# A change to a kernel

A Trainium2 kernel in Tile. Each change is traced through the code before it is run; then its result is given, and at the end why.

## The inputs

From the reference program:

~~~python
D_MODEL = 1024
BATCH = 1
SEQ = 128
DEPTH = 2
DEC_BATCH = 1
DEC_SEQ = 512
PAST_LEN = 128
GRID_W = 64
HEAD_DIM = 64
NA_HEADS = 4
NA_WIN_R = 8
NA_WIN_C = 16
MLA_HEADS = 4
MLA_NOPE = 64
MLA_ROPE = 32
MLA_V = 64
MLA_Q_RANK = 192
MLA_KV_RANK = 128
SWA_HEADS = 4
SWA_KV_HEADS = 2
SWA_WINDOW = 128
SWA_BLOCK = 128
POOL_WINDOWS = (2, 4, 8, 16)
POOL_GROUP = 64
N_POOL = len(POOL_WINDOWS)
POOL_WIDTH = N_POOL * POOL_GROUP
BRANCH_W = 256
N_BRANCH = 4
D_FF = 2752
CONV_W = 3
Q_BLOCK = 128
ROPE_BASE = 10000.0
EPS = 1e-6
NEG_INF = -1e30
ATT_SCALE = HEAD_DIM ** -0.5
MLA_SCALE = (MLA_NOPE + MLA_ROPE) ** -0.5
IN_A = 3 * NA_HEADS * HEAD_DIM
IN_B = MLA_Q_RANK + MLA_KV_RANK + MLA_ROPE
IN_C = (SWA_HEADS + 2 * SWA_KV_HEADS) * HEAD_DIM
IN_D = POOL_WIDTH
IN_DIM = IN_A + IN_B + IN_C + IN_D
kernel_name = 'hybrid_diffusion_prefix_trunk_step'
~~~

The reference program's inputs, by name, type and shape:

~~~text
x_prompt: float32 [1, 128, 1024]
x_sample: float32 [1, 512, 1024]
cache_na_k: float32 [1, 2, 128, 4, 64]
cache_na_v: float32 [1, 2, 128, 4, 64]
cache_mla_ckv: float32 [1, 2, 128, 128]
cache_mla_krope: float32 [1, 2, 128, 32]
cache_swa_k: float32 [1, 2, 128, 2, 64]
cache_swa_v: float32 [1, 2, 128, 2, 64]
c: float32 [1, 1024]
c_ctx: float32 [1024]
w_mod: float32 [2, 1024, 6144]
b_mod: float32 [2, 6144]
g_attn_pre: float32 [2, 1024]
g_attn_post: float32 [2, 1024]
g_ffn_pre: float32 [2, 1024]
g_ffn_post: float32 [2, 1024]
w_in: float32 [2, 1024, 1888]
w_gate: float32 [2, 1024, 4096]
b_gate: float32 [2, 4096]
na_rpb: float32 [2, 4, 15, 31]
mla_q_norm: float32 [2, 192]
mla_w_uq: float32 [2, 192, 384]
mla_kv_norm: float32 [2, 128]
mla_w_ukv: float32 [2, 128, 512]
swa_sink: float32 [2, 4]
pool_w: float32 [2, 4, 64, 64]
pool_scale: float32 [2, 256]
w_branch: float32 [2, 4, 256, 1024]
w_out: float32 [2, 1024, 1024]
ffn_w_up: float32 [2, 1024, 5504]
ffn_conv: float32 [2, 3, 5504]
ffn_w_down: float32 [2, 2752, 1024]
~~~

## The kernel

This version passes the check below. Parts that the changes do not touch are left out, as marked.

~~~python
import numpy as np
import concourse.bacc as bacc
import concourse.bass as bass
import concourse.tile as tile
from concourse import mybir
from concourse.bass_utils import run_bass_kernel_spmd
F32 = mybir.dt.float32
F32R = mybir.dt.float32r
AF = mybir.ActivationFunctionType
ALU = mybir.AluOpType
PSUM = bass.MemoryType.PSUM
DRAM = bass.MemoryType.DRAM
AX = mybir.AxisListType.X
D = 1024
# ... lines 15 to 17 left out
TOK = 640
# ... lines 19 to 21 left out
MLA_SCALE = 96.0 ** -0.5
# ... lines 23 to 33 left out
C_ID, C_J, C_COSC, C_SINC, C_COSB, C_SINB, C_WIN, C_TP, C_TN, C_COR, C_INV = np.cumsum(
    [0, 128, 128, 256, 256, 128, 128, 64, 128, 128, 32]).tolist()
C_N = C_INV + 2
def constants():
# ... lines 38 to 42 left out
    def rope(half, pos):
        inv = f(10000.0) ** (-np.arange(half, dtype=f) / f(half))
        ang = pos.astype(f)[:, None] * inv.astype(f)[None, :]
        return np.cos(ang).astype(f), np.sin(ang).astype(f)
    t = np.arange(512)
    for half, c0, s0 in ((16, C_COSC, C_SINC), (8, C_COSB, C_SINB)):
        cr, sr = rope(half, t // 64)
        cc, sc = rope(half, t % 64)
        cos = np.concatenate([cr, cr, cc, cc], 1)
        sin = np.concatenate([-sr, sr, -sc, sc], 1)
        w = 4 * half
        for tab, o in ((cos, c0), (sin, s0)):
# ... lines 55 to 58 left out
    out[:, C_WIN:C_WIN + 64] = np.where((w >= start) & (w < start + 16), 0.0, NEG)
    i, j = p[:, None], p[None, :]
    out[:, C_TP:C_TP + 128] = np.where(j >= i, 0.0, NEG)
    out[:, C_TN:C_TN + 128] = np.where(j <= i, 0.0, NEG)
    for tile_i in range(2):
        for g in range(2):
            win = (2, 4, 8, 16)[tile_i * 2 + g]
            rows = slice(64 * g, 64 * g + 64)
# ... lines 67 to 76 left out
class Kernel:
    def __init__(self, nc, tc, i, o, cst, depth=DEPTH):
        self.nc, self.tc, self.i, self.o, self.depth = nc, tc, i, o, depth
        self.cst_dram = cst
        self.uid = 0
    def pool(self, name, bufs=1, space=None, side=None):
# ... lines 83 to 87 left out
        return self.tc.tile_pool(name=name, bufs=bufs, reuse_waits="tile", **kw)
    def t(self, pool, shape, tag, dt=F32, bufs=None):
        self.uid += 1
        kw = {} if bufs is None else {'bufs': bufs}
        return pool.tile(list(shape), dt, tag=tag, name=f"{tag}_{self.uid}", **kw)
    def ps(self, tag):
        return self.t(self.psp, [128, 512], tag, bufs=PSB[tag])
    def unit(self, src, a, b):
        nc = self.nc
        n = a * b
# ... lines 98 to 104 stand in the diff
    def split(self, hi, lo, src, scale=None):
        nc = self.nc
        if scale is None:
            nc.scalar.copy(hi, src)
            nc.vector.tensor_tensor(out=lo, in0=src, in1=hi.bitcast(F32), op=ALU.subtract)
        else:
            nc.scalar.mul(hi, src, scale)
            nc.vector.scalar_tensor_tensor(out=lo, in0=src, scalar=scale, in1=hi.bitcast(F32),
                                           op0=ALU.mult, op1=ALU.subtract)
    def row(self, n):
        return self.t(self.st, [128, 128], "row", bufs=1)[:n]
    def transpose(self, out, in_, ident):
        self.nc.tensor.transpose(out, in_, ident)
    def run(self):
        nc, tc = self.nc, self.tc
        from contextlib import ExitStack
        with ExitStack() as es:
            es.enter_context(nc.allow_low_precision("operands split exactly into two float32r parts"))
            self.psp = es.enter_context(self.pool("psum", space=PSUM))
            self.cp = es.enter_context(self.pool("const"))
            self.st = es.enter_context(self.pool("stat"))
# ... lines 126 to 129 left out
            self.cst = self.t(self.cp, [128, C_N], "cst")
            nc.scalar.dma_start(out=self.cst, in_=self.cst_dram)
            self.ident = self.cst[:, C_ID:C_ID + 128]
            self.J = self.cst[:, C_J:C_J + 128]
# ... lines 134 to 136 left out
            self.xin.append(self.i['x_prompt'][0])
            self.hT = self.t(self.hp, [128, 2, KT, TOK], "hT", F32R)
            self.acc = self.t(self.hp, [128, KT * TOK], "acc")
# ... lines 140 to 144 left out
            with self.pool("start", bufs=8) as sp:
# ... lines 146 to 149 left out
                for t in range(NT):
                    if t:
                        nc.sync.dma_start(out=x[:, t, :], in_=self.xin[t])
                    junk = self.t(self.hp, [128, 2, 1280], "yx", bufs=2)[:, 0, :D]
# ... lines 154 to 165 left out
        nc.scalar.activation(th, rows, AF.Tanh, scale=0.5)
        nc.vector.scalar_tensor_tensor(out=th, in0=th, scalar=1.0, in1=rows, op0=ALU.add, op1=ALU.mult)
        ps = self.ps("tr")
        self.transpose(ps[:, :16], th, self.ident[:16, :16])
        self.sc = self.t(self.cp, [128, KT, 2], "silu_c")
        nc.vector.tensor_scalar(self.sc, ps[:, :16].rearrange("p (s k) -> p k s", s=2), 0.5, None,
                                op0=ALU.mult)
    def params(self, l):
        nc, i = self.nc, self.i
        L = {'l': l}
# ... lines 176 to 185 left out
        ps = self.ps("tr")
# ... lines 187 to 196 left out
        sink = self.t(self.cp, [128, 4], f"sink{l}")
# ... lines 198 to 219 left out
            ps = self.ps("tr")
# ... lines 221 to 223 left out
    def mod_units(self, l, start=None):
        nc, i = self.nc, self.i
        L = self.lay[l]
        for b in range(3):
            ps = self.ps("py")
            for k in range(KT):
                w = self.t(self.wp if start is None or b else start, [128, 2048], "w")
                nc.sync.dma_start(out=w, in_=i['w_mod'][l, 128 * k:128 * k + 128, b * 2048:b * 2048 + 2048])
                for g in range(4):
                    nc.tensor.matmul(ps[32 * g:32 * g + 2, :], lhsT=self.sc[:, k, :],
                                     rhs=w[:, 512 * g:512 * g + 512], start=k == 0, stop=k == KT - 1,
                                     tile_position=(0, 32 * g))
# ... lines 236 to 238 left out
    def mod_rows(self, l, b, ps, start):
        nc = self.nc
        L = self.lay[l]
# ... lines 242 to 254 left out
        tr = self.ps("tr")
        for k in range(4):
            self.transpose(tr[:, 128 * k:128 * k + 128], rows[:, 128 * k:128 * k + 128], self.ident)
        tv = tr.rearrange("p (b g r) -> p g b r", b=4, g=4)
# ... lines 259 to 268 left out
    def mod_gate(self, l, half):
        nc, i = self.nc, self.i
        L = self.lay[l]
# ... lines 272 to 275 left out
        bias = i['b_mod'][l, (3 * half + 2) * D:(3 * half + 3) * D].rearrange("(k p) -> k p", p=128)
# ... lines 277 to 292 left out
        nc.scalar.activation(junk, xt, AF.Square, accum_out=ss)
        r = self.rstd(ss, D)
        nc.vector.tensor_scalar(y, xt, r, None, op0=ALU.mult)
    def modulate(self, t, y, f, L, half):
# ... lines 297 to 300 left out
        for q in range(2):
            ps = self.ps("tr")
            pv = ps.rearrange("p (k n) -> p k n", k=4)
# ... lines 304 to 327 left out
    def nat(self, ps, t, units, n, c0=0):
# ... lines 329 to 348 left out
    def sweep(self, weights_outer, parts, offs):
# ... lines 350 to 357 left out
        if weights_outer:
            pss = [self.ps("mm" if t < 3 else "sc") for t in range(NT)]
# ... lines 360 to 365 left out
                ps = self.ps("mm")
# ... lines 367 to 369 left out
    def win(self, l, c0, n, a):
        src = self.i['w_in'][l, :, c0:c0 + n].rearrange("(k p) n -> p k n", p=128)
        return [self.unit(src[:, a * u:a * u + a, :], a, n) for u in range(KT // a)]
    def attention_phase(self, l, mod, units):
        nc, i, tc = self.nc, self.i, self.tc
        L = self.lay[l]
# ... lines 376 to 378 left out
        with self.pool("att_r", side="right") as ap:
            self.ap, self.lp = ap, lp
            C = self.proj_c(l, units)
            yD = self.mixer_d(l)
            A = self.proj_a(l)
# ... lines 384 to 388 left out
            with tc.issue_after(self.anchor):
                self.taps(l)
                if l + 1 < self.depth:
                    self.lay.append(self.params(l + 1))
            left.__exit__(None, None, None)
            self.gates(l, 0, yA, mod, (0, 0, 0, 0, 0, 1, 2, 2))
            left = self.pool("out_l", side="left")
            lp = left.__enter__()
            self.mT = self.t(lp, [128, 2, KT, TOK], "mT", F32R)
            self.gates(l, 1, yB, mod, (2, 2, 2, 2, 1, 1, 1, 0), last=True)
            if l == 0:
                for half in range(2):
                    self.mod_gate(l, half)
        with self.pool("out_r", side="right") as rp:
# ... lines 403 to 409 stand in the diff
        return x.rearrange("p (b a d) -> p a b d", a=2, b=2)
    def rope(self, out, x, heads, half, t, cos0, sin0, paired=False):
        nc = self.nc
        w = 4 * half
        cos = self.cst[:, cos0 + t * w:cos0 + t * w + w].unsqueeze(1)
        tmp = self.stage()[:, :heads * w]
        if paired:
            o3, t3 = self.pair_order(out), tmp.rearrange("p (a b d) -> p a b d", a=2, b=2)
            x3 = x.rearrange("p (a b d) -> p a b d", a=2, b=2)
            cos = cos.unsqueeze(1).to_broadcast([128, 2, 2, w])
        else:
            o3, t3, x3 = [v.rearrange("p (h d) -> p h d", d=w) for v in (out, tmp, x)]
            cos = cos.to_broadcast([128, heads, w])
        nc.vector.tensor_tensor(out=o3, in0=x3, in1=cos, op=ALU.mult)
        sin = self.cst[:, sin0 + t * w:sin0 + t * w + w].rearrange("p (a b d) -> p a b d", a=2, b=2)
        t4 = tmp.rearrange("p (h a b d) -> p h a b d", a=2, b=2, d=half)
        x4 = x.rearrange("p (h a b d) -> p h a b d", a=2, b=2, d=half)
        for b in range(2):
            nc.vector.tensor_tensor(out=t4[:, :, :, b, :], in0=x4[:, :, :, 1 - b, :],
                                    in1=sin[:, :, b, :].unsqueeze(1).to_broadcast([128, heads, 2, half]), op=ALU.mult)
        nc.vector.tensor_tensor(out=o3, in0=o3, in1=t3, op=ALU.add)
    def units_c(self, l):
        return self.win(l, NC0, 256, 4), self.win(l, NC0 + 256, 256, 4)
    def proj_c(self, l, units):
        nc, i, lp = self.nc, self.i, self.lp
        q_u, kv_u = units
        B = self.t(lp, [128, 3328], "cb")
        qT = B[:, 0:1280].rearrange("p (a n) -> p a n", a=2)
        kT = B[:, 1280:2176]
        v = B[:, 2176:2944].rearrange("p (k n) -> p k n", k=6)
        ck = self.stage()
        nc.scalar.dma_start(out=ck[:, :128], in_=i['cache_swa_k'][0, l].rearrange("t h d -> t (h d)"))
        nc.scalar.dma_start(out=v[:, 0, :], in_=i['cache_swa_v'][0, l].rearrange("t h d -> t (h d)"))
        for t in range(NT):
            pq, pk = self.ps("mm"), self.ps("mm")
            self.nat(pq[:, :256], t, q_u, 256)
            self.nat(pk[:, :256], t, kv_u, 256)
            s = self.stage()
            if t < 4:
                self.rope(s[:, :256], pq[:, :256], 4, 16, t, C_COSC, C_SINC, paired=True)
                self.rope(s[:, 256:384], pk[:, :128], 2, 16, t, C_COSC, C_SINC)
            else:
                nc.scalar.copy(self.pair_order(s[:, :256]), pq[:, :256].rearrange("p (a b d) -> p a b d", a=2, b=2))
                nc.vector.tensor_copy(s[:, 256:384], pk[:, :128])
            nc.scalar.copy(v[:, 1 + t, :], pk[:, 128:256])
            tr = self.ps("tr")
            tv = tr.rearrange("p (k n) -> p k n", k=4)
            for k in range(3):
                self.transpose(tv[:, k, :], s[:, 128 * k:128 * k + 128], self.ident)
            nc.vector.tensor_scalar(qT[:, :, 128 * t:128 * t + 128], tv[:, 0:2, :], 0.125, None, op0=ALU.mult)
            o = 128 + 128 * t if t < 4 else 768
            nc.scalar.copy(kT[:, o:o + 128], tv[:, 2, :])
            if t == 4:
                nc.scalar.dma_start(out=self.o[6][0, l].rearrange("t h d -> t (h d)"), in_=s[:, 256:384])
                nc.scalar.dma_start(out=self.o[7][0, l].rearrange("t h d -> t (h d)"), in_=v[:, 5, :])
        tr = self.ps("tr")
        self.transpose(tr[:, :128], ck[:, :128], self.ident)
        self.anchor = nc.scalar.copy(kT[:, 0:128], tr[:, :128]).ins
        nc.vector.tensor_copy(kT[:, 640:768], tr[:, :128])
        return qT, kT, v
    def proj_a(self, l):
        nc, i, lp = self.nc, self.i, self.lp
        S = self.t(lp, [128, 17 * 256], "slab", bufs=2)
        qT = S[:, 0:1280].rearrange("p (a n) -> p a n", a=2)
        kT = S[:, 1280:2816].rearrange("p (a n) -> p a n", a=2)
# ... lines 475 to 477 left out
        ck = self.stage()
        nc.scalar.dma_start(out=ck[:, :256], in_=i['cache_na_k'][0, l].rearrange("t h d -> t (h d)"))
        nc.scalar.dma_start(out=v[:, 5, :], in_=i['cache_na_v'][0, l].rearrange("t h d -> t (h d)"))
        for t in range(NT):
            pv = self.ps("mm")
            self.nat(pv[:, :256], t, v_u, 256)
            nc.scalar.copy(v[:, t, :], pv[:, :256])
        nc.scalar.dma_start(out=self.o[3][0, l].rearrange("t h d -> t (h d)"), in_=v[:, 4, :])
        for t in range(NT):
            pq = self.ps("mm")
            self.nat(pq[:, :256], t, q_u, 256)
            s = self.stage()
            nc.scalar.copy(s[:, :256], pq[:, :256])
            tr = self.ps("tr")
            tv = tr.rearrange("p (k n) -> p k n", k=4)
            for k in range(2):
                self.transpose(tv[:, k, :], s[:, 128 * k:128 * k + 128], self.J if t < 4 else self.ident)
            nc.vector.tensor_scalar(qT[:, :, 128 * t:128 * t + 128], tv[:, 0:2, :], 0.125, None, op0=ALU.mult)
        for m in range(2):
            u = self.win(l, 256 + 128 * m, 128, 8)[0]
            for o, n in CH:
                pk = self.ps("mm")
                self.tposed(pk[:, :n], u, (o, n))
                nc.scalar.copy(kT[:, m, o:o + n], pk[:, :n])
        tr = self.ps("tr")
# ... lines 503 to 510 left out
    def mixer_d(self, l):
        nc, i, lp = self.nc, self.i, self.lp
        L = self.lay[l]
        S = self.t(lp, [128, 17 * 256], "slab", bufs=2)
# ... lines 515 to 524 left out
        for m in range(2):
# ... lines 526 to 529 left out
            pk = self.ps("mm")
            self.tposed(pk[:, :384], u, CH[0])
            nc.scalar.copy(x[:, 8:392], pk[:, :384])
            pk = self.ps("mm")
            self.tposed(pk[:, :256], u, CH[1])
            nc.scalar.copy(x[:, 392:520], pk[:, :128])
            nc.scalar.copy(x[:, 528:656], pk[:, 128:256])
            def add(out, a, j0, j1, dm, dpl, p0=0):
                nc.vector.tensor_tensor(out=out[p0:, j0:j1], in0=a[p0:, j0 - dm:j1 - dm],
                                        in1=a[p0:, j0 + dpl:j1 + dpl], op=ALU.add)
            if m == 0:
                add(sa, x, 1, 664, 1, 0)
                add(sb, sa, 2, 663, 1, 1, 64)
                nc.scalar.copy(sb[0:64, 8:656], sa[0:64, 8:656])
                s = sb
            else:
                add(sa, x, 1, 664, 1, 0)
                add(sb, sa, 2, 663, 1, 1)
                add(sa, sb, 4, 661, 2, 2)
                add(sb, sa, 8, 657, 4, 4, 64)
                nc.scalar.copy(sb[0:64, 8:656], sa[0:64, 8:656])
                s = sb
            for o, st, k in ((8, 520, 0), (512, 136, 8)):
                for e in range(2):
                    v = s[:, o + st * e:o + st * e + 8]
                    nc.vector.tensor_tensor(out=v, in0=v, in1=self.cst[:, C_COR + 16 * m + k:C_COR + 16 * m + k + 8],
                                            op=ALU.mult)
            nc.vector.scalar_tensor_tensor(out=dl[m], in0=s[:, 8:656], scalar=self.cst[:, C_INV + m:C_INV + m + 1],
                                           in1=x[:, 8:656], op0=ALU.mult, op1=ALU.subtract)
            sc = L['pscale'][:, m:m + 1]
            for o, n, d0 in ((0, 512, 0), (512, 128, 520)):
                pk = self.ps("sc")
                nc.tensor.matmul(pk[:, :n], lhsT=pw[:, m, :], rhs=dl[m][:, d0:d0 + n], start=True, stop=True)
                nc.scalar.activation(y[:, 0, m, o:o + n], pk[:, :n], AF.Copy, scale=sc)
# ... lines 564 to 602 stand in the diff
        nm, den = self.stat(nh, "nm"), self.stat(nh, "den")
        for g in groups:
            sc = self.ps("sc").rearrange("p (h n) -> p h n", h=4)
            for j, h in enumerate(g):
                sv[h] = sc[:, j, :]
                nc.tensor.matmul(sv[h], lhsT=q_of(h), rhs=k_of(h), start=True, stop=True)
            nc.vector.tensor_reduce(nm[:, g[0]:g[-1] + 1:max(1, g[-1] - g[0])], sc[:, :len(g), :], axis=AX, op=ALU.max,
                                    negate=sink is None)
        if sink is not None:
            nc.vector.tensor_tensor(out=nm, in0=nm, in1=sink, op=ALU.max)
# ... lines 613 to 634 stand in the diff
        nc.vector.tensor_tensor(out=e, in0=sink, in1=nm, op=ALU.add)
        nc.scalar.activation(e, e, AF.Exp)
        nc.vector.tensor_tensor(out=den, in0=den, in1=e, op=ALU.add)
    def att_c(self, l, C):
        nc = self.nc
        qT, kT, v = C
        L = self.lay[l]
        sink = L['sink']
        y = self.new_y()
# ... lines 644 to 676 stand in the diff
        nc.gpsimd.memset(z, 0.0)
        nc.scalar.dma_start(out=z[:, 48:79], in_=i['na_rpb'][l].rearrange("h r c -> (h r) c"))
# ... lines 679 to 693 stand in the diff
        qT, kT, v = A
        with self.tc.issue_after(self.anchor):
            zd = self.bias_tables(l)
# ... lines 697 to 735 stand in the diff
        L = self.lay[l]
        B = self.t(lp, [128, 3328], "cb")
        cqT = B[:96, 0:1280].rearrange("p (a n) -> p a n", a=2)
        ckT = B[:, 1280:2048]
        krT = B[96:128, 0:768]
        wq = B[:96, 2048:2816].rearrange("p (a n) -> p a n", a=2)
        wkv = B[:, 2816:3328]
        nc.scalar.dma_start(out=wq, in_=i['mla_w_uq'][l].rearrange("(a p) n -> p a n", p=96))
        for q in range(2):
# ... lines 745 to 750 left out
        for t in range(NT + 1):
            s = self.stage()
            ss = self.stat(2, "ss2")
            junk = self.t(self.ap, [128, TOK], "P", bufs=2)
            if t < NT:
                pb = self.ps("mm")
                self.nat(pb[:, :352], t, units, 352)
                src = pb
                nc.scalar.activation(junk[:, :192], pb[:, :192], AF.Square, scale=192.0 ** -0.5, accum_out=ss[:, 0:1])
            else:
                src = self.t(self.ap, [128, TOK], "P", bufs=2)
                nc.scalar.dma_start(out=src[:, 192:320], in_=i['cache_mla_ckv'][0, l])
                nc.scalar.dma_start(out=src[:, 320:352], in_=i['cache_mla_krope'][0, l])
                nc.gpsimd.memset(ss[:, 0:1], 1.0)
            nc.scalar.activation(junk[:, 192:320], src[:, 192:320], AF.Square, scale=128.0 ** -0.5,
                                 accum_out=ss[:, 1:2])
            r = self.rstd(ss, 1.0)
            if t < NT:
                nc.vector.tensor_scalar(s[:, :192], src[:, :192], r[:, 0:1], None, op0=ALU.mult)
            nc.vector.tensor_scalar(s[:, 192:320], src[:, 192:320], r[:, 1:2], None, op0=ALU.mult)
            if t < 4:
                self.rope(s[:, 320:352], src[:, 320:352], 1, 8, t, C_COSB, C_SINB)
            else:
                nc.vector.tensor_copy(s[:, 320:352], src[:, 320:352])
            if t == 4:
                raw = self.t(self.ap, [128, TOK], "P", bufs=2)
                nc.scalar.copy(raw[:, :160], src[:, 192:352])
                nc.scalar.dma_start(out=self.o[4][0, l], in_=raw[:, :128])
                nc.scalar.dma_start(out=self.o[5][0, l], in_=raw[:, 128:160])
            tr = self.ps("tr")
            tv = tr.rearrange("p (k n) -> p k n", k=4)
            c = slice(128 * t, 128 * t + 128)
            self.transpose(tv[:, 0, :], s[:, 192:320], self.ident)
            self.transpose(tv[:, 1, :], s[:, 224:352], self.ident)
            if t < NT:
                for a in range(2):
                    self.transpose(tv[:96, 2 + a, :], s[:, 96 * a:96 * a + 96], self.ident)
                nc.scalar.copy(cqT[:, :, c], tv[:96, 2:4, :])
            nc.scalar.copy(ckT[:, c], tv[:, 0, :])
            nc.vector.tensor_copy(krT[:, c], tv[96:128, 1, :])
        y = self.new_y()
        vB = None
        for g in range(2):
            S = self.t(lp, [128, 17 * 256], "slab", bufs=2)
            qT = S[:96, 0:1280].rearrange("p (a n) -> p a n", a=2)
            kT = S[:96, 1280:2816].rearrange("p (a n) -> p a n", a=2)
            if g == 0:
                vB = S[:, 2816:4352].rearrange("p (k n) -> p k n", k=6)
                for k in range(6):
                    pk = self.ps("sc")
                    nc.tensor.matmul(pk[:, :256], lhsT=ckT[:, 128 * k:128 * k + 128], rhs=wkv[:, 256:512],
                                     start=True, stop=True)
                    self.anchor = nc.scalar.copy(vB[:, k, :], pk[:, :256]).ins
            for o, n in ((0, 512), (512, 256)):
                pk = self.ps("sc")
                nc.tensor.matmul(pk[:, :n], lhsT=wkv[:, 128 * g:128 * g + 128], rhs=ckT[:, o:o + n], start=True, stop=True)
                nc.scalar.copy(kT[0:64, 0, o:o + n], pk[0:64, :n])
                nc.vector.tensor_copy(kT[0:64, 1, o:o + n], pk[64:128, :n])
            nc.vector.tensor_copy(out=kT[64:96], in_=krT.unsqueeze(1).to_broadcast([32, 2, 768]))
            for t in range(NT):
                pk = self.ps("sc")
                for a in range(2):
                    nc.tensor.matmul(pk[:, :192], lhsT=cqT[:, a, 128 * t:128 * t + 128], rhs=wq[:, a, 192 * g:192 * g + 192],
                                     start=a == 0, stop=a == 1)
                s = self.stage()
                nc.scalar.copy(s[:, :192], pk[:, :192])
                if t < 4:
                    rp = self.stage()
                    x = s[:, :192].rearrange("p (h d) -> p h d", d=96)[:, :, 64:96]
                    xr = rp[:, 0:64].rearrange("p (h d) -> p h d", d=32)
                    nc.gpsimd.tensor_copy(out=xr, in_=x)
                    self.rope(rp[:, 64:128], rp[:, 0:64], 2, 8, t, C_COSB, C_SINB)
                    nc.gpsimd.tensor_copy(out=x, in_=rp[:, 64:128].rearrange("p (h d) -> p h d", d=32))
                tr = self.ps("tr")
                tv = tr.rearrange("p (k n) -> p k n", k=4)
# ... lines 826 to 837 stand in the diff
                    nc.tensor.matmul(s0, lhsT=q, rhs=kT[:, h, 0:512], start=True, stop=True)
                    nc.tensor.matmul(s1[:, :128], lhsT=q, rhs=kT[:, h, 640:768], start=True, stop=True)
                    m2, nm = self.stat(2, "m2"), self.stat(1, "nm1")
# ... lines 841 to 860 stand in the diff
                    next(fill, None)
            u = self.unit(i['w_gate'][l, :, br * D + 128 * m:br * D + 128 * m + 128].rearrange("(k p) n -> p k n", p=128),
                          KT, 128)
            for o, n in CH:
                pg = self.ps("mm")
                self.tposed(pg[:, :n], u, (o, n))
                th = self.t(self.ap, [128, 384], "th", bufs=2)
                nc.scalar.activation(th[:, :n], pg[:, :n], AF.Tanh, scale=0.5, bias=L['bh'][:, 8 * br + m:8 * br + m + 1])
                pb = self.ps("mm")
                cs = slice(o, o + n)
                ms = slice(128 * m, 128 * m + 128)
                for a in range(2):
                    hi, lo = wb[a]
# ... lines 874 to 877 left out
                if first:
                    nc.vector.scalar_tensor_tensor(out=mg, in0=th[:, :n], scalar=1.0, in1=pb[:, :n], op0=ALU.add,
                                                   op1=ALU.mult)
                else:
                    nc.vector.scalar_tensor_tensor(out=th[:, :n], in0=th[:, :n], scalar=1.0, in1=pb[:, :n],
                                                   op0=ALU.add, op1=ALU.mult)
                    nc.vector.tensor_tensor(out=mg, in0=mg, in1=th[:, :n], op=ALU.add)
                if last:
                    self.split(self.mT[:, 0, m, cs], self.mT[:, 1, m, cs], mg, 0.5)
    def chain(self, x, src, r, dst):
        nc = self.nc
        nc.vector.scalar_tensor_tensor(out=x[:, 0, :D], in0=src, scalar=r, in1=x[:, 0, :D], op0=ALU.mult, op1=ALU.add)
        nc.scalar.dma_start(out=dst, in_=x[:, 0, :D])
    def out_phase(self, l, rp):
        nc, i = self.nc, self.i
        L = self.lay[l]
        G = self.gains(l, 0, rp, "gain", 512, 4)
        yb = self.acc[:, :NT * D].rearrange("p (t n) -> p t n", t=NT)
        ss = self.t(self.st, [128, NT, 2], "fss")
        x_src = self.xin if l == 0 else self.lay[l - 1]['x2']
        for half in range(2):
            units = [self.unit(i['w_out'][l, 256 * u:256 * u + 256, 512 * half:512 * half + 512].rearrange(
                "(a p) n -> p a n", p=128), 2, 512) for u in range(4)]
            hs = slice(512 * half, 512 * half + 512)
# ... lines 902 to 904 left out
            for t, ps in enumerate(pss):
                Gt = G[0 if t < 4 else 1][half]
                junk = self.t(rp, [128, 512], "junk", bufs=2)
                nc.scalar.activation(junk, ps, AF.Square, accum_out=ss[:, t, half:half + 1])
                nc.vector.tensor_tensor(out=yb[:, t, hs], in0=ps, in1=Gt, op=ALU.mult)
                if half == 1:
                    s1 = self.stat(1, "ss")
# ... lines 912 to 917 left out
    def ffn_phase(self, l):
        nc, i = self.nc, self.i
        L = self.lay[l]
# ... lines 921 to 944 left out
        for _ in mod:
# ... lines 946 to 952 left out
    def up_pair(self, l, ks):
        nc, i = self.nc, self.i
        L = self.lay[l]
# ... lines 956 to 970 left out
                ps = self.ps("mm")
# ... lines 972 to 1003 left out
    def unit_pair(self, w):
        nc = self.nc
        raw = self.t(self.rawp, [128, 1024], "raw", bufs=2)
        rv = raw.rearrange("p (a b) -> p a b", b=128)
# ... lines 1008 to 1013 left out
    def down(self, l, g, f0, gts):
        nc, i = self.nc, self.i
        L = self.lay[l]
# ... lines 1017 to 1022 left out
        for half in range(2):
            hs = slice(512 * half, 512 * half + 512)
# ... lines 1025 to 1038 left out
            for t, ps in enumerate(pss):
# ... lines 1040 to 1050 left out
                if half == 1:
                    s1 = self.stat(1, "ss")
# ... lines 1053 to 1061 left out
        raw = self.t(self.rawp, [128, 1024], "raw", bufs=2)
# ... lines 1063 to 1069 left out
def build(nc, tc, ins, outs, cst, depth=DEPTH):
# ... lines 1071 to 1073 left out
def kernel(**inputs):
# ... lines 1075 to 1080 left out
    cst = constants()
# ... lines 1082 to 1088 left out
~~~

## The check

Each version is built for the chip and then run in the instruction-level simulator with its race detector on. The run must end, and the outputs must be finite and agree with the reference within bounds. A version can fail by a data race, a semaphore race, a deadlock, NaN or inf, wrong values, a read of memory that it has not written, or a refusal by the build. The simulator fills memory that was never written with NaN and refuses most reads of bytes that still belong to an earlier tile. Tile gives a tile its slot at its first write; tiles of one tag take their slots in the order in which the code first writes them, while other ready work may be reordered; a deadlock over slots is found when the kernel is built.

## Change 1, to the kernel above

~~~diff
--- before.py
+++ after.py
@@ -98,7 +98,11 @@
         raw = self.t(self.rawp, [128, 1024], "raw", bufs=2)
         rv = raw[:, :n].rearrange("p (a b) -> p a b", b=b)
         w = self.t(self.wp, [128, 2, 1024], "w", F32R)
-        nc.sync.dma_start(out=rv, in_=src)
+        if isinstance(src, list):
+            for j, x in enumerate(src):
+                nc.sync.dma_start(out=rv[64 * j:64 * j + 64], in_=x)
+        else:
+            nc.sync.dma_start(out=rv, in_=src)
         self.split(w[:, 0, :n], w[:, 1, :n], raw[:, :n])
         v = w[:, :, :n].rearrange("p s (a b) -> p s a b", b=b)
         return v[:, 0], v[:, 1]
@@ -403,7 +407,7 @@
             self.out_phase(l, rp)
         left.__exit__(None, None, None)
     def stage(self, n=384):
-        return self.t(self.ap, [128, 384], "stg", bufs=3)
+        return self.t(self.ap, [128, 384], "stg", bufs=2)
     def new_y(self):
         return self.t(self.hp, [128, 2, 2, TOK], "yx", F32R, bufs=2)
     def pair_order(self, x):
@@ -564,39 +568,32 @@
                 nc.vector.scalar_tensor_tensor(out=y[:, 1, m, o:o + n], in0=pk[:, :n], scalar=sc,
                                                in1=y[:, 0, m, o:o + n].bitcast(F32), op0=ALU.mult, op1=ALU.subtract)
         return y
-    def pv(self, P, blocks, vs, out):
+    def attend(self, P, rc, blocks, v_of, py, perm):
         nc = self.nc
         n = len(blocks)
-        pt = self.t(self.ap, [128, 5, 128], "pt", bufs=2)
-        for g in range(0, n, 4):
-            m = min(4, n - g)
-            tr = self.ps("tr")
-            tv = tr.rearrange("p (k n) -> p k n", k=4)
+        m = min(4, n)
+        for j in range(2):
+            nc.vector.tensor_scalar(P[j][:, :128 * n], P[j][:, :128 * n], rc[:, j:j + 1], None, op0=ALU.mult)
+        pt = self.t(self.ap, [128, 2, 5, 128], "pt", bufs=1)
+        for j in range(2):
+            tv = self.ps("tr").rearrange("p (k n) -> p k n", k=4)
             for k in range(m):
-                b = blocks[g + k]
-                self.transpose(tv[:, k, :], P[:, 128 * b:128 * b + 128], self.ident)
-            e = nc.scalar.copy if g == 0 else nc.vector.tensor_copy
-            e(pt[:, g:g + m, :], tv[:, :m, :])
+                self.transpose(tv[:, k, :], P[j][:, 128 * k:128 * k + 128], perm)
+            (nc.vector.tensor_copy if j else nc.scalar.copy)(pt[:, j, :m, :], tv[:, :m, :])
+        if n > 4:
+            tv = self.ps("tr").rearrange("p (k n) -> p k n", k=4)
+            for j in range(2):
+                self.transpose(tv[:, j, :], P[j][:, 512:640], perm)
+            nc.scalar.copy(pt[:, :, 4, :], tv[:, :2, :])
         for k in range(n):
-            nc.tensor.matmul(out, lhsT=pt[:, k, :], rhs=vs[k], start=k == 0, stop=k == n - 1)
-    def finish(self, py, den, nh, t, y, k0, perm):
-        nc = self.nc
-        rc = self.t(self.st, [128, nh], "rc", bufs=3)
-        nc.vector.reciprocal(rc, den)
-        yn = self.t(self.ap, [128, 512], "yn", bufs=1)[:, :64 * nh]
-        nc.vector.tensor_tensor(out=yn.rearrange("p (h d) -> p h d", d=64),
-                                in0=py[:, :64 * nh].rearrange("p (h d) -> p h d", d=64),
-                                in1=rc.unsqueeze(2).to_broadcast([128, nh, 64]), op=ALU.mult)
-        tr = self.ps("tr")
-        m = nh // 2
-        tv = tr[:, :128 * m].rearrange("p (k n) -> p k n", k=m)
-        for k in range(m):
-            self.transpose(tv[:, k, :], yn[:, 128 * k:128 * k + 128], perm)
-        c = slice(128 * t, 128 * t + 128)
-        self.split(y[:, 0, k0:k0 + m, c], y[:, 1, k0:k0 + m, c], tv)
+            for j in range(2):
+                nc.tensor.matmul(py[64 * j:64 * j + 64, :], lhsT=v_of(j, blocks[k]), rhs=pt[:, j, k, :], start=k == 0,
+                                 stop=k == n - 1, tile_position=(0, 64 * j))
+    def probs(self):
+        return self.t(self.ap, [128, TOK], "P", bufs=2)
     def stat(self, n, tag):
         return self.t(self.st, [128, n], tag, bufs=3)
-    def ctx_heads(self, q_of, k_of, v_of, groups, scale, sink, y, k0):
+    def ctx_heads(self, q_of, k_of, v_of, groups, place, scale, sink, y, k0):
         nc = self.nc
         nh = sum(len(g) for g in groups)
         sv = {}
@@ -613,22 +610,28 @@
             nc.vector.tensor_scalar(nm, nm, -1.0, None, op0=ALU.mult)
         elif scale != 1.0:
             nc.vector.tensor_scalar(nm, nm, scale, None, op0=ALU.mult)
-        P = self.t(self.ap, [128, TOK], "P", bufs=2)
+        P = self.probs()
+        pv = P[:, :128 * nh].rearrange("p (h n) -> p h n", h=nh)
         for h in range(nh):
-            nc.scalar.activation(P[:, 128 * h:128 * h + 128], sv[h], AF.Exp, bias=nm[:, h:h + 1], scale=scale,
+            nc.scalar.activation(pv[:, h, :], sv[h], AF.Exp, bias=nm[:, h:h + 1], scale=scale,
                                  accum_out=den[:, h:h + 1])
         if sink is not None:
             self.sink_den(den, nm, sink, nh)
-        tr = self.ps("tr")
-        tv = tr.rearrange("p (k n) -> p k n", k=4)
+        rc = self.stat(nh, "rc")
+        nc.vector.reciprocal(rc, den)
+        nc.vector.tensor_tensor(out=pv, in0=pv, in1=rc.unsqueeze(2).to_broadcast([128, nh, 128]), op=ALU.mult)
+        tv = self.ps("tr").rearrange("p (k n) -> p k n", k=4)
         for h in range(nh):
-            self.transpose(tv[:, h, :], P[:, 128 * h:128 * h + 128], self.ident)
-        pt = self.t(self.ap, [128, 5, 128], "pt", bufs=2)
+            self.transpose(tv[:, h, :], pv[:, h, :], self.ident)
+        pt = self.t(self.ap, [128, 2, 5, 128], "pt", bufs=1).rearrange("p a b n -> p (a b) n")
         nc.scalar.copy(pt[:, :nh, :], tv[:, :nh, :])
-        py = self.ps("py")
-        for h in range(nh):
-            nc.tensor.matmul(py[:, 64 * h:64 * h + 64], lhsT=pt[:, h, :], rhs=v_of(h), start=True, stop=True)
-        self.finish(py, den, nh, 4, y, k0, self.ident)
+        m = nh // 2
+        py = self.ps("py")[:, :128 * m].rearrange("p (a n) -> p a n", a=m)
+        for h in sorted(range(nh), key=place):
+            a, j = place(h)
+            nc.tensor.matmul(py[64 * j:64 * j + 64, a, :], lhsT=v_of(h), rhs=pt[:, h, :], start=True, stop=True,
+                             tile_position=(0, 64 * j))
+        self.split(y[:, 0, k0:k0 + m, 512:640], y[:, 1, k0:k0 + m, 512:640], py)
     def sink_den(self, den, nm, sink, nh):
         nc = self.nc
         e = self.stat(nh, "se")
@@ -644,33 +647,37 @@
         spans = ((0, 384), (0, 512), (256, 512), (384, 384))
         vblk = ((0, 1, 2), (0, 1, 2, 3), (2, 3, 4, 0), (3, 4, 0))
         masks = (((256, 1),), ((128, 0), (384, 1)), ((0, 0), (256, 1)), ((0, 0),))
-        self.ctx_heads(lambda h: self._qc(qT, h, 4), lambda h: kT[64 * (h // 2):64 * (h // 2) + 64, 768:896],
-                       lambda h: v[:, 5, 64 * (h // 2):64 * (h // 2) + 64], ((0, 1), (2, 3)), 1.0,
-                       sink, y, 0)
-        for t in range(4):
-            k0, n = spans[t]
+        qc = lambda h, t: qT[64 * (h // 2):64 * (h // 2) + 64, h % 2, 128 * t:128 * t + 128]
+        self.ctx_heads(lambda h: qc(h, 4), lambda h: kT[64 * (h // 2):64 * (h // 2) + 64, 768:896],
+                       lambda h: v[:, 5, 64 * (h // 2):64 * (h // 2) + 64], ((0, 1), (2, 3)),
+                       lambda h: (h % 2, h // 2), 1.0, sink, y, 0)
+        for a in range(2):
+            sk = sink[:, a::2]
             py = self.ps("py")
-            nm, den = self.stat(4, "nm"), self.stat(4, "den")
-            Ps = []
-            for h in range(4):
-                b = 64 * (h // 2)
-                sc = self.ps("sc")
-                nc.tensor.matmul(sc[:, :n], lhsT=self._qc(qT, h, t), rhs=kT[b:b + 64, k0:k0 + n], start=True, stop=True)
-                for o, w in masks[t]:
-                    c0 = C_TN if w else C_TP
-                    nc.vector.tensor_tensor(out=sc[:, o:o + 128], in0=sc[:, o:o + 128],
-                                            in1=self.cst[:, c0:c0 + 128], op=ALU.add)
-                nc.vector.tensor_reduce(nm[:, h:h + 1], sc[:, :n], axis=AX, op=ALU.max)
-                nc.vector.tensor_scalar(nm[:, h:h + 1], nm[:, h:h + 1], sink[:, h:h + 1], -1.0, op0=ALU.max,
-                                        op1=ALU.mult)
-                P = self.t(self.ap, [128, TOK], "P", bufs=2)
-                nc.scalar.activation(P[:, :n], sc[:, :n], AF.Exp, bias=nm[:, h:h + 1], accum_out=den[:, h:h + 1])
-                self.pv(P, range(n // 128), [v[:, q, b:b + 64] for q in vblk[t]], py[:, 64 * h:64 * h + 64])
-            self.sink_den(den, nm, sink, 4)
-            self.finish(py, den, 4, t, y, 0, self.ident)
+            for t in range(4):
+                k0, n = spans[t]
+                nm, den, rc = self.stat(2, "nm"), self.stat(2, "den"), self.stat(2, "rc")
+                scs = [self.ps("sc") for _ in range(2)]
+                P = []
+                for j in range(2):
+                    nc.tensor.matmul(scs[j][:, :n], lhsT=qc(a + 2 * j, t), rhs=kT[64 * j:64 * j + 64, k0:k0 + n],
+                                     start=True, stop=True)
+                for j, sc in enumerate(scs):
+                    for o, w in masks[t]:
+                        c0 = C_TN if w else C_TP
+                        nc.vector.tensor_tensor(out=sc[:, o:o + 128], in0=sc[:, o:o + 128],
+                                                in1=self.cst[:, c0:c0 + 128], op=ALU.add)
+                    nc.vector.tensor_reduce(nm[:, j:j + 1], sc[:, :n], axis=AX, op=ALU.max)
+                    nc.vector.tensor_scalar(nm[:, j:j + 1], nm[:, j:j + 1], sk[:, j:j + 1], -1.0, op0=ALU.max,
+                                            op1=ALU.mult)
+                    P.append(self.probs())
+                    nc.scalar.activation(P[j][:, :n], sc[:, :n], AF.Exp, bias=nm[:, j:j + 1], accum_out=den[:, j:j + 1])
+                self.sink_den(den, nm, sk, 2)
+                nc.vector.reciprocal(rc, den)
+                self.attend(P, rc, vblk[t], lambda j, b: v[:, b, 64 * j:64 * j + 64], py[:, 128 * t:128 * t + 128],
+                            self.ident)
+            self.split(y[:, 0, a, :512], y[:, 1, a, :512], py)
         return y
-    def _qc(self, qT, h, t):
-        return qT[64 * (h // 2):64 * (h // 2) + 64, h % 2, 128 * t:128 * t + 128]
     def bias_tables(self, l):
         nc, i = self.nc, self.i
         z = self.row(60)
@@ -679,15 +686,16 @@
         zd = self.t(self.dp, [4, 15, 128], f"zd{l}")
         nc.scalar.dma_start(out=zd.rearrange("h r c -> (h r) c"), in_=z)
         return zd
-    def bias(self, zd, h):
-        nc = self.nc
-        T = self.t(self.ap, [128, 14, 64], "T", bufs=1)
-        for g in range(2):
-            base = zd[h, 1 - g:15 - g, 0:64]
-            src = bass.AP(base.tensor, base.offset, [[1, 64], [128, 14], [1, 64]])
-            nc.scalar.dma_start(out=T[64 * g:64 * g + 64], in_=src)
+    def bias(self, zd, g):
+        nc = self.nc
+        T = self.t(self.ap, [128, 28, 64], "T", bufs=1)
+        for j in range(2):
+            for e in range(2):
+                base = zd[2 * g + j, 1 - e:15 - e, 0:64]
+                src = bass.AP(base.tensor, base.offset, [[1, 64], [128, 14], [1, 64]])
+                nc.scalar.dma_start(out=T[64 * e:64 * e + 64, 14 * j:14 * j + 14, :], in_=src)
         nc.vector.tensor_tensor(out=T, in0=T,
-                                in1=self.cst[:, C_WIN:C_WIN + 64].unsqueeze(1).to_broadcast([128, 14, 64]), op=ALU.add)
+                                in1=self.cst[:, C_WIN:C_WIN + 64].unsqueeze(1).to_broadcast([128, 28, 64]), op=ALU.add)
         return T
     def att_a(self, l, A):
         nc = self.nc
@@ -697,39 +705,36 @@
         y = self.new_y()
         hs = lambda h: slice(64 * (h % 2), 64 * (h % 2) + 64)
         self.ctx_heads(lambda h: qT[hs(h), h // 2, 512:640], lambda h: kT[hs(h), h // 2, 512:640],
-                       lambda h: v[:, 4, 64 * h:64 * h + 64], ((0, 2), (1, 3)), 1.0, None, y, 0)
+                       lambda h: v[:, 4, 64 * h:64 * h + 64], ((0, 2), (1, 3)), lambda h: (h // 2, h % 2), 1.0,
+                       None, y, 0)
         for g in range(2):
-            yns = self.t(self.ap, [128, 512], "yn", bufs=1)
-            for h in (2 * g, 2 * g + 1):
-                T = self.bias(zd, h)
-                for t in range(4):
-                    q = qT[hs(h), g, 128 * t:128 * t + 128]
-                    s0, s1 = self.ps("sc"), self.ps("sc")
-                    nc.tensor.matmul(s0, lhsT=q, rhs=kT[hs(h), g, 0:512], start=True, stop=True)
-                    nc.tensor.matmul(s1[:, :128], lhsT=q, rhs=kT[hs(h), g, 640:768], start=True, stop=True)
-                    m0, nm = self.stat(1, "m0"), self.stat(1, "nm1")
-                    P = self.t(self.ap, [128, TOK], "P", bufs=2)
-                    nc.vector.tensor_reduce(m0, s1[:, :128], axis=AX, op=ALU.max)
-                    nc.vector.tensor_tensor_reduce(
-                        out=P[:, :512], in0=s0, in1=T[:, 6 - 2 * t:14 - 2 * t, :].rearrange("p a b -> p (a b)"),
-                        scale=1.0, scalar=m0, op0=ALU.add, op1=ALU.max, accum_out=nm)
-                    nc.vector.tensor_scalar(nm, nm, -1.0, None, op0=ALU.mult)
-                    d = self.stat(2, "d2")
-                    nc.scalar.activation(P[:, :512], P[:, :512], AF.Exp, bias=nm, accum_out=d[:, 0:1])
-                    nc.scalar.activation(P[:, 512:640], s1[:, :128], AF.Exp, bias=nm, accum_out=d[:, 1:2])
-                    den = self.stat(1, "den1")
-                    nc.vector.tensor_tensor(out=den, in0=d[:, 0:1], in1=d[:, 1:2], op=ALU.add)
-                    py = self.ps("py")
-                    self.pv(P, range(5), [v[:, k, 64 * h:64 * h + 64] for k in (0, 1, 2, 3, 5)], py[:, :64])
-                    rc = self.stat(1, "rc1")
-                    nc.vector.reciprocal(rc, den)
-                    yn = yns[:, 128 * t:128 * t + 128]
-                    nc.vector.tensor_scalar(yn[:, 64 * (h % 2):64 * (h % 2) + 64], py[:, :64], rc, None, op0=ALU.mult)
-                    if h % 2 == 1:
-                        tr = self.ps("tr")
-                        self.transpose(tr[:, :128], yn, self.J)
-                        c = slice(128 * t, 128 * t + 128)
-                        self.split(y[:, 0, g, c], y[:, 1, g, c], tr[:, :128])
+            T = self.bias(zd, g)
+            py = self.ps("py")
+            for t in range(4):
+                nm, den, rc, m0 = self.stat(2, "nm"), self.stat(2, "den"), self.stat(2, "rc"), self.stat(2, "m0")
+                P = []
+                for k0, n in ((640, 128), (0, 512)):
+                    scs = [self.ps("sc")[:, :n] for _ in range(2)]
+                    for j, sc in enumerate(scs):
+                        nc.tensor.matmul(sc, lhsT=qT[hs(j), g, 128 * t:128 * t + 128], rhs=kT[hs(j), g, k0:k0 + n],
+                                         start=True, stop=True)
+                    for j, sc in enumerate(scs):
+                        if k0:
+                            P.append(self.probs())
+                            nc.vector.tensor_reduce(m0[:, j:j + 1], sc, axis=AX, op=ALU.max)
+                            nc.scalar.copy(P[j][:, 512:640], sc)
+                        else:
+                            o = 14 * j + 6 - 2 * t
+                            nc.vector.tensor_tensor_reduce(
+                                out=P[j][:, :512], in0=sc, in1=T[:, o:o + 8, :].rearrange("p a b -> p (a b)"),
+                                scale=1.0, scalar=m0[:, j:j + 1], op0=ALU.add, op1=ALU.max, accum_out=nm[:, j:j + 1])
+                nc.vector.tensor_scalar(nm, nm, -1.0, None, op0=ALU.mult)
+                for j in range(2):
+                    nc.scalar.activation(P[j], P[j], AF.Exp, bias=nm[:, j:j + 1], accum_out=den[:, j:j + 1])
+                nc.vector.reciprocal(rc, den)
+                self.attend(P, rc, (0, 1, 2, 3, 5), lambda j, b: v[:, b, 128 * g + 64 * j:128 * g + 64 * j + 64],
+                            py[:, 128 * t:128 * t + 128], self.J)
+            self.split(y[:, 0, g, :512], y[:, 1, g, :512], py)
         return y
     def att_b(self, l):
         nc, i, lp = self.nc, self.i, self.lp
@@ -826,12 +831,13 @@
                 for a in range(2):
                     self.transpose(tv[:96, a, :], s[:, 96 * a:96 * a + 96], self.ident)
                 nc.vector.tensor_copy(qT[:, :, 128 * t:128 * t + 128], tv[:96, 0:2, :])
-            self.ctx_heads(lambda h: qT[:, h, 512:640], lambda h: kT[:, h, 512:640],
-                           lambda h: vB[:, 4, 128 * g + 64 * h:128 * g + 64 * h + 64], ((0, 1),), MLA_SCALE, None, y, g)
+            vh = lambda j, b: vB[:, b, 128 * g + 64 * j:128 * g + 64 * j + 64]
+            self.ctx_heads(lambda h: qT[:, h, 512:640], lambda h: kT[:, h, 512:640], lambda h: vh(h, 4), ((0, 1),),
+                           lambda h: (0, h), MLA_SCALE, None, y, g)
+            py = self.ps("py")
             for t in range(4):
-                py = self.ps("py")
-                den = self.stat(2, "den")
-                d = self.stat(4, "d4")
+                den, rc, d = self.stat(2, "den"), self.stat(2, "rc"), self.stat(4, "d4")
+                P = []
                 for h in range(2):
                     q = qT[:, h, 128 * t:128 * t + 128]
                     s0, s1 = self.ps("sc"), self.ps("sc")
@@ -841,20 +847,25 @@
                     nc.vector.tensor_reduce(m2[:, 0:1], s0, axis=AX, op=ALU.max)
                     nc.vector.tensor_reduce(m2[:, 1:2], s1[:, :128], axis=AX, op=ALU.max)
                     nc.vector.tensor_scalar(nm, m2[:, 0:1], m2[:, 1:2], -MLA_SCALE, op0=ALU.max, op1=ALU.mult)
-                    P = self.t(self.ap, [128, TOK], "P", bufs=2)
-                    nc.scalar.activation(P[:, :512], s0, AF.Exp, bias=nm, scale=MLA_SCALE, accum_out=d[:, 2 * h:2 * h + 1])
-                    nc.scalar.activation(P[:, 512:640], s1[:, :128], AF.Exp, bias=nm, scale=MLA_SCALE,
+                    P.append(self.probs())
+                    nc.scalar.activation(P[h][:, :512], s0, AF.Exp, bias=nm, scale=MLA_SCALE,
+                                         accum_out=d[:, 2 * h:2 * h + 1])
+                    nc.scalar.activation(P[h][:, 512:640], s1[:, :128], AF.Exp, bias=nm, scale=MLA_SCALE,
                                          accum_out=d[:, 2 * h + 1:2 * h + 2])
-                    self.pv(P, range(5), [vB[:, k, 128 * g + 64 * h:128 * g + 64 * h + 64] for k in (0, 1, 2, 3, 5)],
-                            py[:, 64 * h:64 * h + 64])
                 d2 = d.rearrange("p (h s) -> p h s", s=2)
                 nc.vector.tensor_tensor(out=den, in0=d2[:, :, 0], in1=d2[:, :, 1], op=ALU.add)
-                self.finish(py, den, 2, t, y, g, self.ident)
+                nc.vector.reciprocal(rc, den)
+                self.attend(P, rc, (0, 1, 2, 3, 5), vh, py[:, 128 * t:128 * t + 128], self.ident)
+            self.split(y[:, 0, g, :512], y[:, 1, g, :512], py)
         return y
     def gates(self, l, br, y, fill=None, counts=(), first=False, last=False):
         nc, i = self.nc, self.i
         L = self.lay[l]
-        wb = [self.unit(i['w_branch'][l, br, 128 * a:128 * a + 128, :].unsqueeze(1), 1, D) for a in range(2)]
+        src = i['w_branch'][l, br]
+        if br == 2:
+            wb = [self.unit([src[64 * h:64 * h + 64, :].unsqueeze(1) for h in (a, a + 2)], 1, D) for a in range(2)]
+        else:
+            wb = [self.unit(src[128 * a:128 * a + 128, :].unsqueeze(1), 1, D) for a in range(2)]
         for m in range(KT):
             if fill is not None:
                 for _ in range(counts[m]):
~~~

### Trace

1. The hunks, in order.
- `unit`: a list source gives two `nc.sync.dma_start` loads into `rv[0:64]` and `rv[64:128]` of one "raw" tile.
- `stage`: tag "stg", [128, 384], goes from `bufs=3` to `bufs=2`.
- `pv` and `finish` become `attend`: P is scaled by `rc`, "pt" is [128, 2, 5, 128] with `bufs=1`, and `py` is written transposed in two column tiles. "yn" is gone. `probs` names tag "P", `bufs=2`.
- `ctx_heads`: gains `place`, an "rc" stat, scaling of P, and matmuls into `py[64*j:64*j+64, a, :]`.
- `att_c`: head pairs (a, a+2), one "py" for four t, two "sc" and two "P" per t.
- `bias`: T is [128, 28, 64], filled by four DMAs.
- `att_a`: pairs of heads, "sc" in two rounds, one Exp over 640 columns.
- `att_b`: P list, one "py" per g, `attend`.
- `gates`: for `br == 2` the `w_branch` rows are taken as heads a and a+2.

2. `unit` with a list. For a=0 the sources are `src[0:64]` and `src[128:192]`, each unsqueezed to [64, 1, 1024]. The targets `rv[0:64]` and `rv[64:128]` have b=1024 and a=1, so the shapes match. All 128 partitions are written before `self.split` reads `raw[:, :n]`. This closes.

3. Space in the `ap` pool, per partition. T grows from 14·64·4 = 3584 to 7168 bytes, +3584. "yn" goes, 512·4 = 2048. "stg" loses one slot of 384·4 = 1536. "pt" was 2·5·128·4 = 5120 and is 1·2·5·128·4 = 5120. The sum is 3584 − 2048 − 1536 = 0. "P" is unchanged. The `st` pool changes by a few small stats only. No overflow comes from the `ap` pool.

4. "stg" with two slots. The question is whether any code holds three such tiles at once. The users are `rope` (`tmp = self.stage()[:, :heads * w]`), `proj_c`, `proj_a` and `att_b`.

5. `proj_c`, the first user in `attention_phase`. `ck = self.stage()` is first written by `nc.scalar.dma_start(out=ck[:, :128], ...)`: slot 0. Its last reader is `self.transpose(tr[:, :128], ck[:, :128], self.ident)`, after the t loop.
In trip t=0, `s = self.stage()` is first written inside the first `self.rope` by `tensor_tensor(out=o3, in0=x3, in1=cos, ...)`: slot 1. Then `tmp` is first written by `tensor_tensor(out=t4[:, :, :, b, :], ...)`: it needs a third tile.
Slot 1 cannot be freed: `out=o3, in0=o3, in1=t3` still writes `s` from `tmp`, and the transposes of `s` follow. Slot 0 can be freed only once ck's transpose has run.

6. Could the scheduler run ck's transpose early, as its input is ready after one DMA? Its output is a "tr" tile asked for after the loop. Tiles of one tag are first written in code order, so the "tr" of t=0 comes before it. That tile's first write is `self.transpose(tv[:, k, :], s[:, 128 * k:128 * k + 128], self.ident)`, k=0, which reads `s[:, 0:128]`, finished only by the final add of `rope`, which needs `tmp`.
The cycle is: `tmp` waits for ck's release; ck's transpose waits for the "tr" of t=0 to be written first; that write waits for `s`; `s` waits for `tmp`. With three slots `tmp` took slot 2, and the second rope's `tmp` took it again after the first was released. With two, nothing opens the cycle. The first trip is enough; middle and last trips are never reached.

7. `att_b`, the same tag. For t < 4 in the g loop, `s` is written by `nc.scalar.copy(s[:, :192], pk[:, :192])`, `rp = self.stage()` by the GpSimd copy, and `self.rope(rp[:, 64:128], rp[:, 0:64], ...)` asks for `tmp`. Both `s` and `rp` are still needed by `nc.gpsimd.tensor_copy(out=x, in_=rp[:, 64:128]...)`, which comes after the rope. That is three live tiles with no other tag involved, so this is a second, independent cycle. `proj_a` holds only ck and `s`, which fits in two.

8. Does an illegal operand stop the build sooner, while instructions are recorded? In `attend`, lhsT is [128, 64], rhs [128, 128], and the output is partitions 64j to 64j+63 at `tile_position=(0, 64 * j)`. The Trainium skill (TensorE: Matmul & The Clock Gate) says the column position must match the output's start partition; 0 and 64 do. One column block of 128 fp32 lies in one bank.
`split(..., py)` has one PSUM input and one SBUF input, `hi`. `tensor_tensor_reduce` reads `sc` from PSUM and T from SBUF. GpSimd touches no PSUM. `sk = sink[:, a::2]` gives [128, 2] and `sk[:, j]` is head a+2j. None is refused by a printed rule.

9. Accumulation in `py`. The groups of j=0 and j=1 interleave with `start=k == 0` in one bank, on partitions 0-63 and 64-127. The Trainium skill (PSUM — Partial Sum Buffer) says `first_mm` clears the bank on the written quadrants only, so the two do not clear each other. The four t ranges are finished one after the other, and clearing bits leaves data in place. Values stay right.

10. Other slots. `attend` keeps P[0] and P[1]: two slots, both written before the transposes. In `att_a` the round (640, 128) takes two "sc" and its readers finish before the round (0, 512) needs them; no reader waits on the second round. The single "pt" is freed by the matmuls that read it. These close.

11. Indices. T for j=1, t=0 is rows 20 to 27 of 28; for j=0, t=3 rows 0 to 7. Exp over P[j] reads columns 0 to 639: 0-511 come from the reduce and 512-639 from `nc.scalar.copy(P[j][:, 512:640], sc)`. In `att_c`, y block a holds heads a and a+2, which the `br == 2` rows match; the `gates` call that passes this y stands in left-out lines.

12. Weighing. The rewritten attention gives no fault in the printed lines. The one-line cut of "stg" to two slots starves `rope` in `proj_c` at t=0, and again in `att_b`. The first is certain on every schedule, because tag order pins both "stg" and "tr". The forecast is a deadlock over slots, found when the kernel is built.

Verdict before the run: it deadlocks (chance of passing: 3 in 100).

### Result

The version deadlocked.

~~~text
DeadlockException: Deadlock detected!
Tile row_800_4429 (needed by I-4430, InstMemset from kernel.py::216) is waiting for a slot of tag 'row' of pool 'stat' (bufs=1); all of that tag's slots are held by row_334_2320.
Tile w_120_802 (needed by I-804, InstTensorCopy from kernel.py::112) is waiting for a slot of tag 'w' of pool 'w' (bufs=5); all of that tag's slots are held by w_114_725, w_38_190, w_40_195, w_42_200, w_44_205.
Tile raw_128_886 (needed by I-888, InstDMACopy from kernel.py::105) is waiting for a slot of tag 'raw' of pool 'raw' (bufs=2); all of that tag's slots are held by raw_119_801, raw_126_881.
Tile cb_530_3428 (needed by I-3429, InstDMACopy from kernel.py::748) is waiting for a slot of tag 'cb' of pool 'att_l' (bufs=1); all of that tag's slots are held by cb_80_375.
Tile stg_85_430 (needed by I-432, InstTensorTensor from kernel.py::432) is waiting for a slot of tag 'stg' of pool 'att_r' (bufs=2); all of that tag's slots are held by stg_81_376, stg_84_429.
Tile mm_89_448 (needed by I-473, InstMatmult from kernel.py::341) is waiting for a slot of tag 'mm' of pool 'psum' (bufs=3); all of that tag's slots are held by mm_82_379, mm_83_380, mm_88_447.
If the tiles on a line above must be live at the same time, raise bufs= for their tag or give some of them another tag.
  line 1096, in kernel: with tile.TileContext(nc) as tc:
~~~

## Trying a fix

Steps 5 to 7 found it: `stg_85_430`, the rope's `tmp`, waits for `ck` (`stg_81_376`) and `s` (`stg_84_429`). Moving `tmp` to tag "P" leaves two live "stg" tiles in `proj_c` and `att_b`, keeps `bufs=2`, and adds no space.

~~~diff
--- before.py
+++ after.py
@@ -417,5 +417,5 @@
         w = 4 * half
         cos = self.cst[:, cos0 + t * w:cos0 + t * w + w].unsqueeze(1)
-        tmp = self.stage()[:, :heads * w]
+        tmp = self.probs()[:, :heads * w]
         if paired:
             o3, t3 = self.pair_order(out), tmp.rearrange("p (a b d) -> p a b d", a=2, b=2)
~~~

In code order at most two "stg" tiles now live together: `ck` and `s`, or `s` and `rp`. A "P" slot is always obtainable: `proj_c` holds no other "P", and in `att_b` the earlier ones, such as `junk`, need nothing later. The 256 columns needed fit in 640. The pool total stays the same. What remains is a fault in the new attention code that the deadlock hid, or a left-out "stg" user; a pass is likely. Chance of passing: 83 in 100.

The patched version passed the check.

The pass confirms that `tmp` no longer starves on "stg", and that the check finds no fault in the new attention code behind the deadlock. The patch cures the fault; it was not run on a chip. `rope` now shares the two "P" slots with `junk` and the attention rows. Restoring `bufs=3` would take 1536 bytes more per partition; that was not run. No run tested the `att_b` part alone.

## Why change 1 failed

What decides the case is that Tile gives a slot at the first write and keeps the first writes of one tag in code order; the check states both. A late reader that makes the first write of a tile of another tag therefore cannot run ahead of the earlier tiles of that tag to free its own input; here the "tr" of t=0 stands before it and waits for `tmp`.

Before the change, `bufs=3` protected the same `rope` lines: the third slot went to `tmp`.

On a chip. The build stops while the instructions are being ordered, so no program exists and nothing reaches a chip.

The trace in hindsight. Steps 5 and 6 decided it, and the cycle they describe holds. Step 6's closing remark that the middle and last trips are never reached is false: by the order of the tile numbers `mm_88_447` is `pq` of t=1, and the message shows it holding a slot, so part of that trip had been ordered. The cycle needs nothing from it.

The second cycle of step 7, in the g loop of `att_b`, was not seen in a run, since the "stg" tag was already stuck in `proj_c`; the patched version does not have it.

Step 7's remark on `proj_a` and step 10's on "sc" leaned partly on left-out lines: the reader of `ck` and the "sc" count.

To carry over. When a tag's `bufs` is cut, count the tiles of that tag alive at once, including those a helper such as `rope` allocates inside and one loaded before a loop but read after it. Then check whether another tag's first-write order stops that late reader from running early.
